# Transformer block with differential and stick-breaking attention, adaptive modulation, feed-forward

A Trainium2 kernel in Tile, and a series of changes to it. Each change is traced through the code, then its result is given.

The kernel normalises and modulates nine row tiles (eight prompt, one sample), projects them for eight attention units, applies the output projection and runs a feed-forward over sixteen blocks of 256 hidden columns. Most matrix products use a high and a low F32R part, mostly made by `split`: ScalarE copies the high part, and VectorE or GpSimd subtracts it. While attention steps run, a `Filler` list advances projection and modulation generators in paced portions, and `until` drains whatever a coming step needs. Tiles rotate through tags with fixed slot counts (`BUFS` in SBUF, two banks per PSUM tag), and the tracked accesses to each tile supply the waits between engines. Gate rows and residuals pass through the DRAM tiles `gD` and `xD`.

## The inputs

The reference program's inputs, by name, type and shape:

~~~text
x_prompt: float32 [1, 1024, 1024]
x_sample: float32 [1, 64, 1024]
c_prompt: float32 [1, 1024]
c_sample: float32 [1, 1024]
cache_diff_k: float32 [1, 1, 1024, 4, 128]
cache_diff_v: float32 [1, 1, 1024, 4, 128]
cache_sb_k: float32 [1, 1, 1024, 8, 64]
cache_sb_v: float32 [1, 1, 1024, 8, 64]
w_ada: float32 [1, 1024, 6144]
b_ada: float32 [1, 6144]
g_pre_mix: float32 [1, 1024]
g_post_mix: float32 [1, 1024]
w_in: float32 [1, 1024, 3072]
lambda_q1: float32 [1, 64]
lambda_k1: float32 [1, 64]
lambda_q2: float32 [1, 64]
lambda_k2: float32 [1, 64]
diff_subln_g: float32 [1, 128]
w_out: float32 [1, 1024, 1024]
g_pre_ffn: float32 [1, 1024]
g_post_ffn: float32 [1, 1024]
w_up: float32 [1, 1024, 4096]
w_down: float32 [1, 4096, 1024]
~~~

## The kernel

This version passes the check below. Parts that the changes do not touch are left out, as marked.

~~~python
from contextlib import ExitStack
from itertools import chain
import numpy as np
import concourse.bass as bass
import concourse.tile as tile
from concourse import mybir
from concourse.masks import make_identity
F32 = mybir.dt.float32
F32R = mybir.dt.float32r
BF16 = mybir.dt.bfloat16
AF = mybir.ActivationFunctionType
ALU = mybir.AluOpType
P = 128
D = 1024
KT = D // P
TP = 1024
TS = 64
PAST = 1024
DFF = 4096
EPS = 1e-6
LAM_INIT = 0.2
BIG = 1e30
GRP = ((0, 384), (384, 384), (768, 320))
NTT = 9
def fr(ap):
    return ap.bitcast(F32)
def build(tc, I, O):
    nc = tc.nc
    ctx = ExitStack()
    sb = ctx.enter_context(tc.tile_pool(name="sb", bufs=1))
    pp = ctx.enter_context(tc.tile_pool(name="pp", bufs=2, space=bass.MemoryType.PSUM))
    dr = ctx.enter_context(tc.tile_pool(name="dr", bufs=1, space=bass.MemoryType.DRAM))
    at = tc.tile_pool(name="at", bufs=1)
    atp = at.__enter__()
    BUFS = dict(h=6, w=6, raw=3, qk=10, v=2, s=11)
    def big(name, tag, shape, dt=F32R):
        return sb.tile(shape, dt, tag=tag, name=name, bufs=BUFS[tag])
    def small(shape, name, tag, dt=F32, bufs=2):
        return sb.tile(shape, dt, tag=tag, name=name, bufs=bufs)
    def brief(shape, name, tag, dt=F32, bufs=2):
        return atp.tile(shape, dt, tag=tag, name=name, bufs=bufs)
    def bank(name, tag):
        return pp.tile([P, 512], F32, tag=tag, name=name)
    load = nc.sync.dma_start
    mm = nc.tensor.matmul
    def split(src, hi, lo, eh=None, el=None):
        (eh or nc.scalar.copy)(hi, src)
        (el or nc.vector).tensor_tensor(lo, src, fr(hi), ALU.subtract)
    def halves(name, n=2):
        return [big(f"{name}_{i}", "s", [P, 512], F32) for i in range(n)]
    ident = sb.tile([P, P], F32, name="ident")
    make_identity(nc, ident)
    mhalf = sb.tile([P, 1], F32, name="mhalf")
    nc.vector.memset(mhalf, -0.5)
    zero = brief([P, P], "zero", "od", bufs=1)
    nc.vector.memset(zero, 0.0)
    def rstd(ss, rows, name, add=EPS, inv=1.0 / D):
        r = small([P, 1], name, "rs", bufs=4)
        nc.gpsimd.tensor_scalar(r[:rows], ss, inv, add, ALU.mult, ALU.add)
        nc.gpsimd.tensor_tensor(r[:rows], r[:rows], mhalf[:rows], ALU.pow)
        return r
    def sumsq(srcs, rows, name, scratch):
        ss = small([P, 2], name, "ss", bufs=4)
        for i, (a, jk) in enumerate(zip(srcs, scratch)):
            nc.scalar.activation(jk[:rows, : a.shape[-1]], a, AF.Square, accum_out=ss[:rows, i : i + 1])
        if len(srcs) == 2:
            nc.gpsimd.tensor_tensor(ss[:rows, 0:1], ss[:rows, 0:1], ss[:rows, 1:2], ALU.add)
        return ss[:rows, 0:1]
    x_p = I["x_prompt"].rearrange("b t d -> (b t) d")
    x_s = I["x_sample"].rearrange("b t d -> (b t) d")
    def x_rows(m):
        return (x_p[m * P : (m + 1) * P, :], P) if m < 8 else (x_s, TS)
    def load_halves(tiles, src, rows):
        for i, t in enumerate(tiles):
            load(t[:rows], src[:, 512 * i : 512 * i + 512])
    def group_tiles(name):
        return [[big(f"{name}{c}{g}", "h", [P, KT, 384]) for c in "hl"] for g in range(3)]
    def load_x(m):
        src, rows = x_rows(m)
        if m < 3:
            xs = halves(f"x{m}")
            load_halves(xs, src, rows)
        else:
            x = big(f"x{m}", "qk" if m < 8 else "v", [P, 1024], F32)
            load(x[:rows], src)
            xs = [x[:, :512], x[:, 512:]]
        return xs
    xn = [load_x(m) for m in range(3)]
    cs = brief([65, P], "cs", "mx", bufs=1)
    colT = sb.tile([P, 24], F32, name="colT")
# ... lines 91 to 96 left out
    sel = sb.tile([5, 2], F32, name="sel")
    load(sel, I["sel"])
    def norm_rows(xs, rows, name):
        xn = halves("xn" + name)
        r = rstd(sumsq([x[:rows] for x in xs], rows, "ss" + name, xn), rows, "rs" + name)
        for x, y in zip(xs, xn):
            nc.scalar.activation(y[:rows], x[:rows], AF.Copy, scale=r[:rows])
        return xn
    def norm_inplace(xs, m):
        rows = x_rows(m)[1]
        jk = [small([P, 512], f"jk{m}{i}", "ah") for i in range(2)]
        r = rstd(sumsq([x[:rows] for x in xs], rows, f"ssa{m}", jk), rows, f"rsa{m}")
        for x in xs:
            nc.vector.tensor_scalar(x[:rows], x[:rows], r[:rows], None, ALU.mult)
    def rows_T(x, rows, name, tag="tr"):
        ps = bank(f"pt{name}", tag)
        for i in range(4):
            nc.tensor.transpose(ps[:, i * P : i * P + rows], x[:rows, i * P : (i + 1) * P], ident[:rows, :rows])
        return ps.rearrange("p (k c) -> p k c", k=4)[:, :, :rows]
    ps = bank("pcol", "pj")
    nc.tensor.transpose(ps[:, :65], cs, ident[:65, :65])
    cv = ps[:, 49:65].rearrange("p (j k) -> p k j", j=2)
    sc = sb.tile([P, KT, 2], F32, name="sc")
    nc.scalar.activation(sc, cv, AF.Sigmoid)
    nc.vector.tensor_tensor(sc, sc, cv, ALU.mult)
    nc.vector.tensor_copy(colT, ps[:, :24])
    nc.vector.tensor_copy(colE, ps[:, 24:48])
    gsub = sb.tile([P, 1], F32, name="gsub")
    nc.vector.tensor_scalar(gsub, ps[:, 48:49], 1.0 - LAM_INIT, None, ALU.mult)
    sc4 = sb.tile([P, KT, 4], F32R, name="sc4")
    nc.scalar.copy(sc4[:, :, 0:2], sc)
    nc.vector.tensor_tensor(sc4[:, :, 2:4], sc, fr(sc4[:, :, 0:2]), ALU.subtract)
    gD = dr.tile([2, 4, 5, 256], F32, name="gD")
    w_ada = I["w_ada"][0].rearrange("(k p) n -> p k n", p=P)
    def ada_rows(c0, n, name, early=False, late=()):
        ps = bank("pa" + name, "pj")
        w = 1024 // n
        for q in range(KT // w):
            exact = early and q == 3
            raw = big(f"ar{name}{q}", "qk" if early else "raw", [P, w, n], F32)
            load(raw, w_ada[:, w * q : w * q + w, c0 : c0 + n])
            if not exact:
                hi, lo = big(f"ah{name}{q}", "w", [P, w, n]), big(f"al{name}{q}", "w", [P, w, n])
                split(raw, hi, lo)
            if q == 1 and late:
                late.pop()()
            for i in range(w):
                k = w * q + i
                if exact:
                    mm(ps[0:2, :n], lhsT=sc[:, k, :], rhs=raw[:, i, :], start=False, stop=(k == 7))
                else:
                    mm(ps[0:4, :n], lhsT=sc4[:, k, :], rhs=hi[:, i, :], start=(k == 0), stop=False)
                    mm(ps[0:4, :n], lhsT=sc4[:, k, :], rhs=lo[:, i, :], start=False, stop=(k == 7))
                yield n / 1200
        return ps
    def modulation(first, n, cols, name, early=False):
        A = sb.tile([P, KT, 2], F32, name="A" + name)
        B = sb.tile([P, KT, 2], F32, name="B" + name)
        w = n // P
        late = []
        def columns(ps, q, part, c0, nm):
            R = big("R" + nm, "s", [P, 512], F32) if early else brief([5, 256], "R" + nm, "R", bufs=1)
            nc.vector.tensor_copy(R[0:4, :n], ps[0:4, :n])
            ps = bank("pc" + nm, "pj")
            for i in range(w):
                mm(ps[:, 2 * i : 2 * i + 2], lhsT=R[0:4, i * P : (i + 1) * P], rhs=sel[0:4, 0:2], start=True, stop=True)
            col = lambda c: cols[:, c : c + w].unsqueeze(2).broadcast_to([P, w, 2])
            o = (B, A)[part][:, w * q : w * q + w, :]
            nc.vector.tensor_tensor(o, ps[:, 0 : 2 * w].rearrange("p (k j) -> p k j", j=2), col(8 + (c0 - first) // P), ALU.add)
            if part:
                nc.vector.scalar_tensor_tensor(o, o, 1.0, col(w * q), ALU.add, ALU.mult)
        def gen():
            for q in range(D // n):
                for part in range(2):
                    nm = f"{name}{q}{part}"
                    c0 = first + D * part + n * q
                    ps = yield from ada_rows(c0, n, nm, early, late)
                    late.append(lambda a=(ps, q, part, c0, nm): columns(*a))
                    if not early:
                        late.pop()()
            if late:
                late.pop()()
        return A, B, gen()
    def gate_rows(first, name, slot):
        for q in range(4):
            ps = yield from ada_rows(first + 256 * q, 256, f"{name}{q}")
            R = brief([5, 256], f"R{name}{q}", "R", bufs=1)
            load(R[4:5, :], I["b_ada"][:, first + 256 * q : first + 256 * q + 256])
            nc.vector.tensor_copy(R[0:4], ps[0:4, :256])
            load(gD[slot, q], R)
    def gate(gpost, name, slot, tag):
        GG = big("G" + name, tag, [P, 2, 1024], F32)
        for j, rows in ((0, P), (1, TS)):
            load(GG[:rows, j], gpost[0].partition_broadcast(rows))
        R = big(f"RG{name}", "raw", [5, 4, 256], F32)
        load(R, gD[slot].rearrange("q r c -> r q c"))
        for half in range(2):
            cols = slice(512 * half, 512 * half + 512)
            for j, rows in ((0, P), (1, TS)):
                ps = bank(f"pg{name}{half}{rows}", "pj")
                mm(ps[:rows, :], lhsT=sel[:, j : j + 1].broadcast_to([5, rows]), rhs=R[:, 2 * half : 2 * half + 2], start=True, stop=True)
                nc.vector.tensor_tensor(GG[:rows, j, cols], ps[:rows, :], GG[:rows, j, cols], ALU.mult)
        return GG
    for m in range(3):
        norm_inplace(xn[m], m)
    xp = [[rows_T(xn[m][half], P, f"a{m}{half}", ("tr", "qk", "pv")[m]) for half in range(2)] for m in range(3)]
    A1, B1, ada1 = modulation(0, 512, colE, "m1", True)
    def split_T(x, half, dst, m, rows, el=None):
        g, off = m // 3, (m % 3) * P
        ks = slice(4 * half, 4 * half + 4)
        hi, lo = (a[:, ks, off : off + rows] for a in dst[g])
        split(x[:, :, :rows], hi, lo, el=el)
        if m == 8:
            nc.vector.tensor_tensor(dst[g][0][:, ks, 320:384], x[:, :, :rows], fr(hi), ALU.subtract)
    def modulated(ps, half, m, A, B, dst, name, el=None):
        rows, j = x_rows(m)[1], int(m == 8)
        xt = big(f"xt{name}{half}", "s", [P, 512], F32).rearrange("p (k c) -> p k c", k=4)
        for i in range(4):
            k = 4 * half + i
            o, a, b = xt[:, i, :rows], A[:, k, j : j + 1], B[:, k, j : j + 1]
            if i % 2 == 0:
                nc.vector.tensor_scalar(o, ps[:, i], a, b, ALU.mult, ALU.add)
            else:
                nc.scalar.activation(o, ps[:, i], AF.Identity, bias=b, scale=a)
        split_T(xt, half, dst, m, rows, el)
    def modulated_T(xn, m, A, B, dst, name, el=None):
        for half in range(2):
            modulated(rows_T(xn[half], x_rows(m)[1], f"{name}{half}"), half, m, A, B, dst, name, el)
    hT = group_tiles("h1")
    for n, m in ((19, 0), (4, 1), (4, 2)):
        for _ in range(n):
            next(ada1)
        modulated(xp[m][0], 0, m, A1, B1, hT, f"a{m}")
    for _ in ada1:
        pass
    for m in range(3):
        modulated(xp[m][1], 1, m, A1, B1, hT, f"a{m}")
    lam4 = small([P, 4, 64], "lam4", "ah")
    for i, n in enumerate(("lambda_q1", "lambda_k1", "lambda_q2", "lambda_k2")):
        load(lam4[:, i, :], I[n][0].partition_broadcast(P))
    nlam = sb.tile([P, 1], F32, name="nlam")
    lsum = sb.tile([P, 2], F32, name="lsum")
    for i in range(2):
        nc.vector.tensor_tensor(lam4[:, 2 * i, :], lam4[:, 2 * i, :], lam4[:, 2 * i + 1, :], ALU.mult)
        nc.scalar.activation(lam4[:, 2 * i + 1, :], lam4[:, 2 * i, :], AF.Copy, accum_out=lsum[:, i : i + 1])
    nc.scalar.activation(lsum, lsum, AF.Exp)
    nc.vector.tensor_tensor(nlam, lsum[:, 1:2], lsum[:, 0:1], ALU.subtract)
    nc.vector.tensor_scalar(nlam, nlam, -LAM_INIT, None, ALU.add)
    sgn = sb.tile([P, 1], F32, name="sgn")
    nc.vector.memset(sgn, 1.0)
    nc.vector.tensor_copy(sgn[64:128], nlam[64:128])
    w_in = I["w_in"][0].rearrange("(k p) n -> p k n", p=P)
    mixD = dr.tile([KT, P, TP + TS], F32, name="mixD")
    xD = dr.tile([NTT, P, D], F32, name="xD")
    smD = dr.tile([8, P, 2, TS], F32, name="smD")
    smV = dr.tile([8, TS, P], F32, name="smV")
    bd = atp.tile([P, 2, P], F32R, name="bd")
    for i in range(2):
        nc.scalar.copy(bd[:, i, :], zero)
    def weights(src, shape, name, tags=("w", "w"), el=None):
        raw = big(name + "r", "raw", shape, F32)
        hi, lo = big(name + "h", tags[0], shape), big(name + "l", tags[1], shape)
        load(raw, src)
        split(raw, hi, lo, el=el or nc.gpsimd)
        return hi, lo
    def dense_T(ps, w, act, g, per=1):
        n = GRP[g][1]
        (wh, wl), (hh, hl) = w, act[g]
        for k in range(KT):
            mm(ps[:, :n], lhsT=wh[:, k, :], rhs=hh[:, k, :n], start=(k == 0), stop=False)
            mm(ps[:, :n], lhsT=wh[:, k, :], rhs=hl[:, k, :n], start=False, stop=False)
            mm(ps[:, :n], lhsT=wl[:, k, :], rhs=hh[:, k, :n], start=False, stop=(k == 7))
            yield 3 * n / 2400
    def unit_cols(u):
        return (u * P, 512 + u * P, 1024 + u * P) if u < 4 else tuple(1536 + 512 * i + (u - 4) * P for i in range(3))
    def family(u):
        return (0, u * P) if u < 4 else (1, (u - 4) * P)
    kout, vout = (
        [O[f"{f}_{c}_{w}"].rearrange("l b t h d -> (l b t) (h d)") for w in ("prompt", "sample") for f in ("diff", "sb")]
        for c in "kv"
    )
    def natural(f, u, g, out, name):
        fam, uc = family(u)
        c0, n = GRP[g]
        nt = 3 if g < 2 else 2
        pt = bank("pn" + name, "tr")
        for i in range(nt):
            nc.tensor.transpose(pt[:, i * P : (i + 1) * P], f[:, i * P : (i + 1) * P], ident)
        if g == 2:
            nc.tensor.transpose(pt[:TS, 256:384], f[:, 256:320], ident)
        o = brief([P, 3, P], "o" + name, "vf", bufs=1)
        ptv = pt[:, :384].rearrange("p (t c) -> p t c", t=3)
        nc.vector.tensor_copy(o[:, :nt], ptv[:, :nt])
        load(out[fam][c0 : c0 + nt * P, uc : uc + P].rearrange("(t p) c -> p t c", p=P), o[:, :nt])
        if g == 2:
            nc.vector.tensor_copy(o[:TS, 2], ptv[:TS, 2])
            load(out[2 + fam][:, uc : uc + P], o[:TS, 2])
        return ptv, o
    U = [dict() for _ in range(8)]
    def proj_weights(u, i):
        c = unit_cols(u)[i]
        return weights(w_in[:, :, c : c + P], [P, KT, P], f"w{'qkv'[i]}{u}")
    def proj_q(u, g, wq):
        c0, n = GRP[g]
        qs = -0.125 if u < 4 else 0.125
        if g == 0:
            U[u]["Q"] = [big(f"Q{u}{m}", "qk", [P, TP]) for m in range(2)]
        Q = U[u]["Q"]
        ps = bank(f"pq{u}{g}", "pj")
        yield from dense_T(ps, wq, hT, g)
        w = min(n, TP - c0)
        for m in range(2):
            r, o = slice(64 * m, 64 * m + 64), slice(64 - 64 * m, 128 - 64 * m)
            nc.scalar.mul(Q[m][r, c0 : c0 + w], ps[r, :w], qs)
            nc.vector.scalar_tensor_tensor(Q[m][o, c0 : c0 + w], ps[r, :w], qs, fr(Q[m][r, c0 : c0 + w]), ALU.mult, ALU.subtract)
        if g == 2:
            qsm = brief([P, TS], f"qsm{u}", "ms", bufs=1)
            nc.scalar.mul(qsm, ps[:, 256:320], qs)
            load(smD[u, :, 0, :], qsm)
# ... lines 316 to 336 left out
    def proj_v(u, g, wv):
# ... lines 338 to 340 left out
        V = U[u]["V"]
# ... lines 342 to 358 left out
    PW = {}
    def proj(u, g):
        for i, f in enumerate((proj_q, proj_k, proj_v)):
            if g == 0 and (u, i) not in PW:
                PW[u, i] = proj_weights(u, i)
            for n, c in enumerate(f(u, g, PW[u, i])):
                yield c
                m = 3 * g + 3 + i
                if u == 0 and g < 2 and n in (0, 4):
                    if n == 0:
                        norm_inplace(xn[m], m)
                    else:
                        modulated_T(xn[m], m, A1, B1, hT, f"a{m}", nc.gpsimd)
                    yield 0.4
    def qk(u, m, t, c0, w, name):
        S = U[u]
        ps = bank(name, "qk")
        r, qt = slice(64 * m, 64 * m + 64), slice(P * t, P * t + P)
        mm(ps[:, :w], lhsT=S["Q"][m][:, qt], rhs=S["Kd"][m][:, c0 : c0 + w], start=True, stop=False)
        mm(ps[:, :w], lhsT=S["Q"][m][r, qt], rhs=S["Kl"][r, c0 : c0 + w], start=False, stop=True)
        return ps[:, :w]
    def chunks(W):
        return [(c, min(512, W - c)) for c in range(0, W, 512)]
    def transposed(srcs, name, kr=P):
        pt = bank("pt" + name, "tr")
        for i, a in enumerate(srcs):
            nc.tensor.transpose(pt[:kr, i * P : (i + 1) * P], a, ident)
        n = len(srcs) * P
        ah, al = (small([P, 512], f"{x}{name}", x, F32R, bufs=2) for x in ("ah", "al"))
        split(pt[:kr, :n], ah[:kr, :n], al[:kr, :n])
        return ah, al
    def apply_rows(po, parts, values):
        n = sum(len(p[0]) for p in parts)
        done = 0
        pend = []
        def times(ah, al, blocks, kr):
            nonlocal done
            for i in range(len(blocks)):
                v = values(done)
                mm(po[:, 0:256], lhsT=ah[:kr, i * P : (i + 1) * P], rhs=v.rearrange("p a d -> p (a d)"), start=(done == 0), stop=False, skip_group_check=True)
                mm(po[:, 0:P], lhsT=al[:kr, i * P : (i + 1) * P], rhs=v[:, 0, :], start=False, stop=(done == n - 1), skip_group_check=True)
                done += 1
        for blocks, kr, name, pre in parts:
            if pre:
                pre()
            pend.append((*transposed(blocks, name, kr), blocks, kr))
            yield 0.11 * len(blocks)
            if len(pend) == 2:
                times(*pend.pop(0))
                yield 0.8
        yield 0.1
        while pend:
            times(*pend.pop(0))
            yield 0.8
    tables = {}
    def exp_rows(e, mn, l, name):
        for i, a in enumerate(e):
            nc.scalar.activation(a, a, AF.Exp, bias=mn, scale=-1.0, accum_out=l[:, i : i + 1])
        for i in range(1, len(e)):
            nc.vector.tensor_tensor(l[:, 0:1], l[:, 0:1], l[:, i : i + 1], ALU.add)
    def to_mix(u, od, rows, c0, mx, dst, name):
        pt = bank(f"pm{name}", "tr")
        nc.tensor.transpose(pt[:, :rows], od[:rows], ident[:rows, :rows])
        nc.scalar.activation(mx, pt[:, :rows], AF.Copy, scale=gsub)
    mixes = {}
    class Diff:
        def __init__(self, u, t):
            self.u, self.t, self.name = u, t, f"{u}_{t}"
            self.cost = 0.33 * (t + 1) + 0.8 * (1 + t // 4) + 0.1
        def score(self):
            u, t = self.u, self.t
            if t == 0:
                tables[u] = big(f"T{u}", "raw", [P, 1024], F32)
                load(tables[u], I["dist"][u])
            T = tables[u]
# ... lines 434 to 454 left out
        def apply(self):
            u, t = self.u, self.t
            V = U[u]["V"]
# ... lines 458 to 461 left out
                def pre(e0=e0, e1=e1):
                    nc.vector.scalar_tensor_tensor(e0, e1, self.cf, e0, ALU.mult, ALU.add)
# ... lines 464 to 473 left out
            self.od = od
        def finish(self):
            u, t = self.u, self.t
            if t % 2 == 0:
                mixes[u] = brief([P, 256], f"mx{self.name}", "mx", bufs=1)
            mx = mixes[u]
            to_mix(u, self.od, P, t * P, mx[:, (t % 2) * P : (t % 2 + 1) * P], None, self.name)
            if t % 2 == 1:
                load(mixD[u, :, (t - 1) * P : (t + 1) * P], mx)
    def stick(s, kp):
        n = len(s)
        for c in reversed(range(n)):
            w = s[c].shape[-1]
            k = kp[c][:, (1 if c == 0 else 0) : w][:, ::-1]
            nc.vector.tensor_tensor_scan(k, k, k, 1.0 if c == n - 1 else kp[c + 1][:, 0:1], ALU.mult, ALU.bypass)
            nc.vector.tensor_tensor(s[c][:, : w - 1], s[c][:, : w - 1], kp[c][:, 1:w], ALU.mult)
            if c < n - 1:
                nc.gpsimd.tensor_tensor(s[c][:, w - 1 : w], s[c][:, w - 1 : w], kp[c + 1][:, 0:1], ALU.mult)
    def earlier(s, kp, n):
        for a, f in ((s, 0.0), (kp, 1.0)):
            nc.gpsimd.affine_select(a, a, pattern=[[-1, n]], compare_op=ALU.is_gt, fill=f, base=0, channel_multiplier=1)
    class Stick:
        def __init__(self, u, q, hd):
            self.u, self.q, self.hd, self.name = u, q, hd, f"{u}_{q}{hd}"
            self.cost = 0.22 * (4 * q + 3) + 0.43 * (q + 1) + 0.1
# ... lines 499 to 512 left out
        def apply(self):
            u, q, hd = self.u, self.q, self.hd
            r, o = slice(64 * hd, 64 * hd + 64), slice(64 - 64 * hd, 128 - 64 * hd)
            V = U[u]["V"]
            po = bank(f"po{self.name}", "pv")
            pend = []
            def times(jp, ah, al):
                for i in range(2):
                    j = 2 * jp + i
                    v = V[:, j, hd, :]
                    lone = j == 2 * q + 1
                    out = po[:, P:256] if lone else po[:, 0:256]
                    cc = slice(256, 384) if lone else slice(256 * i, 256 * i + 256)
                    mm(out, lhsT=v, rhs=ah[:, cc], start=(j == 0), stop=False, skip_group_check=True)
                    mm(out, lhsT=v, rhs=al[:, cc], start=False, stop=lone, skip_group_check=True)
# ... lines 528 to 545 left out
            if hd == 1:
                load(mixD[u, :, 256 * q : 256 * q + 256], mx)
        def finish(self):
            pass
    ck = [I[n].rearrange("l b (t p) h d -> p (l b t) (h d)", p=P) for n in ("cache_diff_k", "cache_sb_k")]
    cvv = [I[n].rearrange("l b (t p) h d -> p (l b t) (h d)", p=P) for n in ("cache_diff_v", "cache_sb_v")]
    SCH = ((0, 512), (512, 512), (1024, 64))
    class Sample:
        def __init__(self, u):
            self.u, self.name, self.cost = u, f"S{u}", 6.3
        def cache(self):
            u = self.u
            fam, uc = family(u)
            kr = big(f"ckr{u}", "raw", [P, 8, P], F32)
            load(kr, ck[fam][:, :, uc : uc + P])
            vr = big(f"cvr{u}", "raw", [P, 8, P], F32)
            load(vr, cvv[fam][:, :, uc : uc + P])
            kn = small([P, 2, TS], f"kn{u}", "kf")
            load(kn, smD[u])
            vn = small([TS, P], f"vn{u}", "kf")
            load(vn, smV[u])
            kh, kl = (big(f"ck{x}{u}", "qk", [P, PAST]) for x in "hl")
            for half in range(2):
                ps = bank(f"pck{u}{half}", "tr")
                for i in range(4):
                    nc.tensor.transpose(ps[:, i * P : (i + 1) * P], kr[:, 4 * half + i, :], ident)
                cols = slice(512 * half, 512 * half + 512)
                split(ps, kh[:, cols], kl[:, cols])
                yield 0.43
            Kn = brief([P, 2, TS], f"Kn{u}", "Kn", F32R, bufs=1)
            split(kn[:, 1, :], Kn[:, 0, :], Kn[:, 1, :])
            for m in range(2):
                r = slice(64 * m, 64 * m + 64)
                split(kn[r, 0, :], bd[r, 0, r], bd[r, 1, r])
            self.keys = [(kh[:, 0:512], kl[:, 0:512]), (kh[:, 512:], kl[:, 512:]), (Kn[:, 0, :], Kn[:, 1, :])]
            Vn = brief([TS, 2, P], f"Vn{u}", "Vn", F32R, bufs=1)
            split(vn, Vn[:, 0, :], Vn[:, 1, :])
            V = []
            for i in range(2):
                v = big(f"cv{u}{i}", "qk", [P, 4, 2, P])
                split(vr[:, 4 * i : 4 * i + 4], v[:, :, 0, :], v[:, :, 1, :], el=nc.gpsimd)
                V.append(v)
            self.V = lambda j: V[j // 4][:, j % 4] if j < 8 else Vn
        def products(self, c):
            w = SCH[c][1]
            ps = bank(f"pz{self.name}{c}", "qk")
            h_, l_ = self.keys[c]
            mm(ps[:, :w], lhsT=bd[:, 0, :], rhs=h_, start=True, stop=False)
            mm(ps[:, :w], lhsT=bd[:, 0, :], rhs=l_, start=False, stop=False)
            mm(ps[:, :w], lhsT=bd[:, 1, :], rhs=h_, start=False, stop=True)
            return ps[:, :w]
        def row(self, n):
            return halves(f"{n}{self.u}") + [brief([P, TS], f"{n}t{self.u}", "stl", bufs=2)]
        def score(self):
            u = self.u
            yield from self.cache()
            if u < 4:
                T = self.row("Ts")
# ... lines 604 to 629 left out
        def apply(self):
# ... lines 631 to 649 left out
            self.od = od
        def finish(self):
            u = self.u
            ms = brief([P, TS], f"ms{u}", "ms", bufs=1)
            if u < 4:
                to_mix(u, self.od, TS, TP, ms, None, self.name)
            else:
                pt = bank(f"pm{self.name}", "tr")
                nc.tensor.transpose(pt[:64, :P], self.od[:, 0:64], ident)
                nc.scalar.copy(ms[0:64], pt[0:64, 0:64])
                nc.scalar.copy(ms[64:128], pt[0:64, 64:128])
            load(mixD[u, :, TP:], ms)
    def drain(gen):
        for _ in gen:
            pass
    class Filler:
        def __init__(self):
            self.todo, self.debt = [], 0.0
        def add(self, gen, cost, name=None):
            self.todo.append([gen, cost, name])
        def left(self):
            return sum(x[1] for x in self.todo)
        def spend(self, c):
            self.debt += c
            while self.debt > 0 and self.todo:
                x = next(self.todo[0][0], None)
                if x is None:
                    self.todo.pop(0)
                else:
                    self.todo[0][1] -= x
                    self.debt -= x
            if not self.todo:
                self.debt = 0.0
        def cost_to(self, name):
            c = 0.0
            for x in self.todo:
                c += x[1]
                if x[2] == name:
                    return c
            return 0.0
        def until(self, name):
            while any(x[2] == name for x in self.todo):
                drain(self.todo.pop(0)[0])
                self.debt = 0.0
    def merge(a, b):
        a, b = iter(a), iter(b)
        while True:
            x, y = next(a, None), next(b, None)
            if x is None and y is None:
                return
            yield (x or 0.0) + (y or 0.0)
    A2, B2, mod2 = modulation(3 * D, 256, colT, "m2")
    for i in range(3):
        PW[0, i] = proj_weights(0, i)
    xn += [load_x(m) for m in range(3, NTT)]
    fill = Filler()
    sections = []
    for u in range(4):
        sections.append([Diff(u, t) for t in range(8)])
    for u in range(4, 8):
        sections.append([Stick(u, q, hd) for q in range(4) for hd in range(2)])
    for u in range(7):
        if u != 3:
            sections[u + 1].insert(1, Sample(u))
    sections[3].append(Sample(3))
    sections[7].append(Sample(7))
    steps = [st for sec in sections for st in sec]
    need = []
    for u in range(8):
        sec = [st for st in sections[u] if not isinstance(st, Sample)]
        for st, g in zip((sec[0], sec[3], sec[6]) if u < 4 else (sec[0], sec[2], sec[6]), range(3)):
            need.append((steps.index(st), (u, g)))
    cost = [st.cost for st in steps]
    drain(proj(0, 0))
    others = {4: [(gate_rows(2 * D, "r1", 0), 8)], 5: [(mod2, 15)], 6: [(gate_rows(5 * D, "r2", 1), 8)]}
    for u in range(8):
        for g in range(3):
            if u + g:
                fill.add(proj(u, g), 12, (u, g))
        for gen, c in others.get(u, ()):
            fill.add(gen, c)
    drain(steps[0].score())
    prev = None
    for j, st in enumerate(steps):
        nxt = steps[j + 1] if j + 1 < len(steps) else None
        for i, mark in need:
            if i == j + 1:
                fill.until(mark)
        ratio = max([fill.cost_to(mark) / sum(cost[j : i - 1]) for i, mark in need if i > j + 1 and sum(cost[j : i - 1]) > 0] + [0.0])
        for c in merge(st.apply(), nxt.score() if nxt is not None else ()):
            fill.spend(c * ratio)
        if prev is not None:
# ... lines 742 to 762 left out
    GG1 = gate(I["g_post_mix"], "g1", 0, "v")
    def post(name, src2, rows, G, res, out):
        jk = [small([P, 512], f"jk{i}{name}", "ah") for i in range(2)]
        r = rstd(sumsq(src2, rows, "ss" + name, jk), rows, "rs" + name)
        for i in range(2):
            cols = slice(512 * i, 512 * i + 512)
            nc.vector.scalar_tensor_tensor(out[i][:rows], src2[i], r[:rows], G[:rows, cols], ALU.mult, ALU.mult)
            nc.vector.tensor_tensor(out[i][:rows], out[i][:rows], res[i][:rows], ALU.add)
    h2 = [None] * 3
    pend = []
    def tail_T(m, xn):
        g = m // 3
        if h2[g] is None:
            h2[g] = [big(f"h2{c}{g}", "h", [P, KT, 384]) for c in "hl"]
        modulated_T(xn, m, A2, B2, h2, f"b{m}")
    for m in range(NTT):
# ... lines 779 to 784 left out
        for i in range(2):
            ps = bank(f"py{m}{i}", "qk" if i else "pv")
            cols = slice(512 * i, 512 * i + 512)
            for k in range(KT):
                wh, wl = wo[k]
                mm(ps, lhsT=hi[:, k, off : off + P], rhs=wh[:, cols], start=(k == 0), stop=False)
                mm(ps, lhsT=hi[:, k, off : off + P], rhs=wl[:, cols], start=False, stop=(m == 8 and k == 7))
                if m < 8:
                    mm(ps, lhsT=lo[:, k, off : off + P], rhs=wh[:, cols], start=False, stop=(k == 7))
            pss.append(ps)
        if pend:
            tail_T(*pend.pop())
        if m == 8:
            ysm = halves("ysm")
            for i in range(2):
                nc.scalar.copy(ysm[i][:TS], pss[i][64:128, :])
                nc.vector.tensor_tensor(ysm[i][:TS], ysm[i][:TS], pss[i][:TS, :], ALU.add)
            pss = ysm
        xp = halves(f"xp{m}")
        post(f"o{m}", [p[:rows] for p in pss], rows, GG1[:, int(m == 8)], x, xp)
        for i in range(2):
            load(xD[m, :rows, 512 * i : 512 * i + 512], xp[i][:rows])
        pend.append((m, norm_rows(xp, rows, f"b{m}")))
    w_up = I["w_up"][0].rearrange("(k p) n -> p k n", p=P)
    w_dn = I["w_down"][0].rearrange("(j p) n -> p j n", p=P)
    at.__exit__(None, None, None)
    ffp = ctx.enter_context(tc.tile_pool(name="ff", bufs=1))
    acc = [big(f"acc{m}", "qk", [P, 1024], F32) for m in range(NTT)]
    NB = DFF // 256
    def up_tiles(b):
        hid = []
        for g in range(3):
            if g == 2:
                a = big(f"r{b}{g}", "v", [P, 2, 2, 384])
                rh, rl = [a[:, 0, 0], a[:, 0, 1]], [a[:, 1, 0], a[:, 1, 1]]
            else:
                rh = [big(f"rh{b}{g}{i}", "s", [P, 384]) for i in range(2)]
                if g == 0:
                    rl = [big(f"rl{b}{g}{i}", "s", [P, 384]) for i in range(2)]
                else:
                    rl = [small([P, 384], f"rl{b}{g}{i}", ("ah", "al")[i], F32R) for i in range(2)]
            hid.append((rh, rl))
        return hid
    def split_weights(src, shape, name, pool, tag, bufs, el):
        raw = big(name + "r", "raw", shape, F32)
        hi, lo = (pool.tile(shape, F32R, tag=tag, name=name + x, bufs=bufs) for x in "hl")
        load(raw, src)
        split(raw, hi, lo, el=el)
        return hi, lo
    def up_weights(b, i):
        pool, tag, bufs = (sb, "w", BUFS["w"]) if i else (ffp, "w2", 2)
        return split_weights(w_up[:, :, (2 * b + i) * P : (2 * b + i + 1) * P], [P, KT, P], f"wu{b}{i}", pool, tag, bufs, nc.vector)
    def down_weights(b, i, spare=False):
        pool, tag, bufs = (ffp, "w2", 2) if spare else (sb, "w", BUFS["w"])
        return split_weights(w_dn[:, 2 * b + i, :], [P, 1024], f"wd{b}{i}", pool, tag, bufs, nc.vector if i else nc.gpsimd)
    def up(b, i, g, wu, hid):
        n = GRP[g][1]
        rh, rl = hid[g]
        ps = bank(f"pu{b}{g}{i}", "pj")
        drain(dense_T(ps, wu, h2, g))
        sq = small([P, 384], f"sq{b}{g}{i}", "kf")
        nc.scalar.activation(sq[:, :n], ps[:, :n], AF.Relu)
        nc.vector.tensor_tensor(sq[:, :n], sq[:, :n], sq[:, :n], ALU.mult)
        split(sq[:, :n], rh[i][:, :n], rl[i][:, :n])
        if g == 2:
            nc.vector.tensor_tensor(rh[i][:, 320:384], sq[:, 256:320], fr(rh[i][:, 256:320]), ALU.subtract)
    def down(b, m, blocks, then=None):
        g, off = m // 3, (m % 3) * P
        terms = [(hid[g][0][j], hid[g][1][j], wd[j]) for hid, wd in blocks for j in range(2)]
        for i in range(2):
            cols = slice(512 * i, 512 * i + 512)
            ps = bank(f"pd{b}{m}{i}", ("pv", "tr", "qk")[(2 * m + i) % 3])
            for j, (rh, rl, (wh, wl)) in enumerate(terms):
                end = j == len(terms) - 1
                mm(ps, lhsT=rh[:, off : off + P], rhs=wh[:, cols], start=(j == 0), stop=False)
                mm(ps, lhsT=rh[:, off : off + P], rhs=wl[:, cols], start=False, stop=(m == 8 and end))
                if m < 8:
                    mm(ps, lhsT=rl[:, off : off + P], rhs=wh[:, cols], start=False, stop=end)
            if b == 0:
                nc.scalar.copy(acc[m][:, cols], ps)
            else:
                nc.vector.tensor_tensor(acc[m][:, cols], ps, acc[m][:, cols], ALU.add)
            if then:
                then(i, ps)
    y_p = O["y_prompt"].rearrange("b t d -> (b t) d")
    y_s = O["y_sample"].rearrange("b t d -> (b t) d")
    def last_down(b, m, blocks, G):
        rows = P if m < 8 else TS
        ss = small([P, 2], f"ssf{m}", "ss", bufs=4)
        xy = big(f"xy{m}", "h", [P, 2, 1024], F32)
        x, y = xy[:, 0], xy[:, 1]
        load(x[:rows], xD[m, :rows, :])
        def half(i, ps):
            a = acc[m][:, 512 * i : 512 * i + 512]
            if m == 8:
                nc.scalar.copy(ps[:TS], a[64:128])
                nc.vector.tensor_tensor(a[:TS], a[:TS], ps[:TS], ALU.add)
            nc.scalar.activation(ps[:rows], a[:rows], AF.Square, accum_out=ss[:rows, i : i + 1])
            cols = slice(512 * i, 512 * i + 512)
            nc.vector.tensor_tensor(y[:rows, cols], a[:rows], G[:rows, cols], ALU.mult)
        down(b, m, blocks, half)
        def finish():
            nc.gpsimd.tensor_tensor(ss[:rows, 0:1], ss[:rows, 0:1], ss[:rows, 1:2], ALU.add)
            r = rstd(ss[:rows, 0:1], rows, f"rsf{m}")
            out = y_p[m * P : (m + 1) * P, :] if m < 8 else y_s
            for i in range(2):
                cols = slice(512 * i, 512 * i + 512)
                nc.vector.scalar_tensor_tensor(y[:rows, cols], y[:rows, cols], r[:rows], x[:rows, cols], ALU.mult, ALU.add)
                load(out[:, cols], y[:rows, cols])
        return finish
    hid = up_tiles(0)
    wus = [up_weights(0, 0), up_weights(0, 1)]
    for g in range(3):
        if g == 2:
            tail_T(*pend.pop())
        for i in range(2):
            up(0, i, g, wus[i], hid)
    for b in range(NB - 1):
        wd = [down_weights(b, i) for i in range(2)]
        nh = up_tiles(b + 1)
        last = b == NB - 2
        for i in range(2):
            wu = up_weights(b + 1, i)
            for g in range(3):
                up(b + 1, i, g, wu, nh)
            if not last:
                for m in range(5 * i, min(9, 5 * i + 5)):
                    down(b, m, [(hid, wd)])
        if last:
            GG2 = gate(I["g_post_ffn"], "g2", 1, "h")
            wd2 = [down_weights(b + 1, i, i == 0) for i in range(2)]
            done = []
            for m in (8, *range(8)):
                done.append(last_down(b, m, [(hid, wd), (nh, wd2)], GG2[:, int(m == 8)]))
                if len(done) == 2:
                    done.pop(0)()
            done.pop()()
        hid = nh
    ctx.close()
_INS = [
    "x_prompt", "x_sample", "c_prompt", "c_sample", "cache_diff_k", "cache_diff_v", "cache_sb_k", "cache_sb_v",
    "w_ada", "b_ada", "g_pre_mix", "g_post_mix", "w_in", "lambda_q1", "lambda_k1", "lambda_q2", "lambda_k2",
    "diff_subln_g", "w_out", "g_pre_ffn", "g_post_ffn", "w_up", "w_down",
]
_OUTS = [
# ... lines 930 to 935 left out
def constants():
# ... lines 937 to 944 left out
    sel = np.zeros((5, 2), np.float32)
    sel[[0, 2, 4], 0] = 1
    sel[[1, 3, 4], 1] = 1
    return {"dist": dist.astype(np.float32), "dist_s": dist_s.astype(np.float32), "sel": sel}
def kernel(**inputs):
    import concourse.bacc as bacc
    from concourse.bass_utils import run_bass_kernel_spmd
    nc = bacc.Bacc("TRN2", target_bir_lowering=False, num_devices=1)
    arrays, I, O = {}, {}, {}
    given = {n: np.ascontiguousarray(inputs[n]) for n in _INS}
    given.update(constants())
    for name, a in given.items():
        arrays[f"in_{name}"] = a
        I[name] = nc.dram_tensor(f"in_{name}", a.shape, mybir.dt.from_np(a.dtype), kind="ExternalInput").ap()
    for name, shape in _OUTS:
        O[name] = nc.dram_tensor(f"out_{name}", shape, F32, kind="ExternalOutput").ap()
    with tile.TileContext(nc) as tc:
        build(tc, I, O)
    r = run_bass_kernel_spmd(nc, [arrays], core_ids=[0])
    return tuple(r.results[0][f"out_{n}"] for n, _ in _OUTS)
~~~

## The check

Each version is built for the chip and then run in the instruction-level simulator with its race detector on. The run must end, and the outputs must be finite and agree with the reference within bounds. A version can fail by a data race (a PSUM bank conflict among them), a semaphore race, a deadlock, NaN or inf, wrong values, a read of memory that it has not written, or a refusal by the build. The simulator fills memory that was never written with NaN and refuses most reads of bytes that still belong to an earlier tile. Tile gives a tile its slot at its first write; tiles of one tag take their slots in the order in which the code first writes them, while other ready work may be reordered; a deadlock over slots is found when the kernel is built.

## Change 1, to the kernel above

~~~diff
--- before.py
+++ after.py
@@ -188,13 +188,13 @@
         GG = big("G" + name, tag, [P, 2, 1024], F32)
         for j, rows in ((0, P), (1, TS)):
             load(GG[:rows, j], gpost[0].partition_broadcast(rows))
-        R = big(f"RG{name}", "raw", [5, 4, 256], F32)
-        load(R, gD[slot].rearrange("q r c -> r q c"))
         for half in range(2):
+            R = small([5, 2, 256], f"RG{name}{half}", "al")
+            load(R, gD[slot, 2 * half : 2 * half + 2].rearrange("q r c -> r q c"))
             cols = slice(512 * half, 512 * half + 512)
             for j, rows in ((0, P), (1, TS)):
                 ps = bank(f"pg{name}{half}{rows}", "pj")
-                mm(ps[:rows, :], lhsT=sel[:, j : j + 1].broadcast_to([5, rows]), rhs=R[:, 2 * half : 2 * half + 2], start=True, stop=True)
+                mm(ps[:rows, :], lhsT=sel[:, j : j + 1].broadcast_to([5, rows]), rhs=R.rearrange("r q c -> r (q c)"), start=True, stop=True)
                 nc.vector.tensor_tensor(GG[:rows, j, cols], ps[:rows, :], GG[:rows, j, cols], ALU.mult)
         return GG
     for m in range(3):
@@ -721,7 +721,7 @@
             need.append((steps.index(st), (u, g)))
     cost = [st.cost for st in steps]
     drain(proj(0, 0))
-    others = {4: [(gate_rows(2 * D, "r1", 0), 8)], 5: [(mod2, 15)], 6: [(gate_rows(5 * D, "r2", 1), 8)]}
+    others = {4: [(gate_rows(2 * D, "r1", 0), 8)], 5: [(mod2, 15)]}
     for u in range(8):
         for g in range(3):
             if u + g:
@@ -848,7 +848,7 @@
         split(sq[:, :n], rh[i][:, :n], rl[i][:, :n])
         if g == 2:
             nc.vector.tensor_tensor(rh[i][:, 320:384], sq[:, 256:320], fr(rh[i][:, 256:320]), ALU.subtract)
-    def down(b, m, blocks, then=None):
+    def down(b, m, blocks):
         g, off = m // 3, (m % 3) * P
         terms = [(hid[g][0][j], hid[g][1][j], wd[j]) for hid, wd in blocks for j in range(2)]
         for i in range(2):
@@ -864,34 +864,20 @@
                 nc.scalar.copy(acc[m][:, cols], ps)
             else:
                 nc.vector.tensor_tensor(acc[m][:, cols], ps, acc[m][:, cols], ALU.add)
-            if then:
-                then(i, ps)
     y_p = O["y_prompt"].rearrange("b t d -> (b t) d")
     y_s = O["y_sample"].rearrange("b t d -> (b t) d")
-    def last_down(b, m, blocks, G):
+    def finish(m, G):
         rows = P if m < 8 else TS
-        ss = small([P, 2], f"ssf{m}", "ss", bufs=4)
-        xy = big(f"xy{m}", "h", [P, 2, 1024], F32)
-        x, y = xy[:, 0], xy[:, 1]
-        load(x[:rows], xD[m, :rows, :])
-        def half(i, ps):
-            a = acc[m][:, 512 * i : 512 * i + 512]
-            if m == 8:
-                nc.scalar.copy(ps[:TS], a[64:128])
-                nc.vector.tensor_tensor(a[:TS], a[:TS], ps[:TS], ALU.add)
-            nc.scalar.activation(ps[:rows], a[:rows], AF.Square, accum_out=ss[:rows, i : i + 1])
-            cols = slice(512 * i, 512 * i + 512)
-            nc.vector.tensor_tensor(y[:rows, cols], a[:rows], G[:rows, cols], ALU.mult)
-        down(b, m, blocks, half)
-        def finish():
-            nc.gpsimd.tensor_tensor(ss[:rows, 0:1], ss[:rows, 0:1], ss[:rows, 1:2], ALU.add)
-            r = rstd(ss[:rows, 0:1], rows, f"rsf{m}")
-            out = y_p[m * P : (m + 1) * P, :] if m < 8 else y_s
+        a = [acc[m][:, :512], acc[m][:, 512:]]
+        if m == 8:
+            a2 = halves("ya")
             for i in range(2):
-                cols = slice(512 * i, 512 * i + 512)
-                nc.vector.scalar_tensor_tensor(y[:rows, cols], y[:rows, cols], r[:rows], x[:rows, cols], ALU.mult, ALU.add)
-                load(out[:, cols], y[:rows, cols])
-        return finish
+                nc.scalar.copy(a2[i][:TS], a[i][64:128])
+                nc.vector.tensor_tensor(a[i][:TS], a[i][:TS], a2[i][:TS], ALU.add)
+        x = halves(f"xf{m}")
+        load_halves(x, xD[m, :rows, :], rows)
+        post(f"f{m}", [h[:rows] for h in a], rows, G, x, a)
+        load(y_p[m * P : (m + 1) * P, :] if m < 8 else y_s, acc[m][:rows])
     hid = up_tiles(0)
     wus = [up_weights(0, 0), up_weights(0, 1)]
     for g in range(3):
@@ -913,12 +899,9 @@
         if last:
             GG2 = gate(I["g_post_ffn"], "g2", 1, "h")
             wd2 = [down_weights(b + 1, i, i == 0) for i in range(2)]
-            done = []
             for m in (8, *range(8)):
-                done.append(last_down(b, m, [(hid, wd), (nh, wd2)], GG2[:, int(m == 8)]))
-                if len(done) == 2:
-                    done.pop(0)()
-            done.pop()()
+                down(b, m, [(hid, wd), (nh, wd2)])
+                finish(m, GG2[:, int(m == 8)])
         hid = nh
     ctx.close()
 _INS = [
~~~

The change has `gate` load its rows per half into "al" tiles, drops `gate_rows(5 * D, "r2", 1)` from `others`, and replaces `last_down` with `down` followed by a `finish` built on `post`. Two things are to be checked: whether every part of `gD` that `gate` loads for "g2" has been written before, and whether the "al" slots that its `R` tiles take come free without waiting on `GG2`.

`gD` has shape `[2, 4, 5, 256]`, and `gate_rows` fills it with `load(gD[slot, q], R)`, one block of 5 × 256 for each of four `q`. After the diff `others` holds `gate_rows(2 * D, "r1", 0)` and `mod2`. The first stores into slot 0. The second comes from `modulation`, whose `columns` stores into `A` and `B`. The deleted call was the one that carried slot 1. In the last iteration `gate(I["g_post_ffn"], "g2", 1, "h")` still loads `gD[slot, 2 * half : 2 * half + 2]`. For half 0 that is `gD[1, 0:2]`, two blocks in which every element is unwritten.

The tag "al" has two slots, held by the `rl` tiles of group 1, `i` = 1, in blocks 14 and 15. Their readers are the matmuls of `down` for `m` = 3, 4, 5, whose sums go to `acc`; `GG2` enters only in `finish`. The slots therefore come free and the load does run. It reads the simulator's NaN fill, which by way of `GG2` would reach every row of `y_prompt` and `y_sample`.

Verdict: it produces NaN or inf.

Result: the version produced NaN or inf.

~~~text
NonfiniteError: gD_111 has 2560 nan elements, 100%
~~~

## Change 2, to the kernel above

~~~diff
--- before.py
+++ after.py
@@ -871,8 +871,7 @@
     def last_down(b, m, blocks, G):
         rows = P if m < 8 else TS
         ss = small([P, 2], f"ssf{m}", "ss", bufs=4)
-        xy = big(f"xy{m}", "h", [P, 2, 1024], F32)
-        x, y = xy[:, 0], xy[:, 1]
+        x = big(f"xf{m}", "h", [P, 1024], F32)
         load(x[:rows], xD[m, :rows, :])
         def half(i, ps):
             a = acc[m][:, 512 * i : 512 * i + 512]
@@ -880,18 +879,16 @@
                 nc.scalar.copy(ps[:TS], a[64:128])
                 nc.vector.tensor_tensor(a[:TS], a[:TS], ps[:TS], ALU.add)
             nc.scalar.activation(ps[:rows], a[:rows], AF.Square, accum_out=ss[:rows, i : i + 1])
+            nc.vector.tensor_tensor(a[:rows], a[:rows], G[:rows, 512 * i : 512 * i + 512], ALU.mult)
+        down(b, m, blocks, half)
+        nc.gpsimd.tensor_tensor(ss[:rows, 0:1], ss[:rows, 0:1], ss[:rows, 1:2], ALU.add)
+        r = rstd(ss[:rows, 0:1], rows, f"rsf{m}")
+        out = y_p[m * P : (m + 1) * P, :] if m < 8 else y_s
+        for i in range(2):
             cols = slice(512 * i, 512 * i + 512)
-            nc.vector.tensor_tensor(y[:rows, cols], a[:rows], G[:rows, cols], ALU.mult)
-        down(b, m, blocks, half)
-        def finish():
-            nc.gpsimd.tensor_tensor(ss[:rows, 0:1], ss[:rows, 0:1], ss[:rows, 1:2], ALU.add)
-            r = rstd(ss[:rows, 0:1], rows, f"rsf{m}")
-            out = y_p[m * P : (m + 1) * P, :] if m < 8 else y_s
-            for i in range(2):
-                cols = slice(512 * i, 512 * i + 512)
-                nc.vector.scalar_tensor_tensor(y[:rows, cols], y[:rows, cols], r[:rows], x[:rows, cols], ALU.mult, ALU.add)
-                load(out[:, cols], y[:rows, cols])
-        return finish
+            a = acc[m][:rows, cols]
+            nc.vector.scalar_tensor_tensor(a, a, r[:rows], x[:rows, cols], ALU.mult, ALU.add)
+            load(out[:, cols], a)
     hid = up_tiles(0)
     wus = [up_weights(0, 0), up_weights(0, 1)]
     for g in range(3):
@@ -913,12 +910,8 @@
         if last:
             GG2 = gate(I["g_post_ffn"], "g2", 1, "h")
             wd2 = [down_weights(b + 1, i, i == 0) for i in range(2)]
-            done = []
             for m in (8, *range(8)):
-                done.append(last_down(b, m, [(hid, wd), (nh, wd2)], GG2[:, int(m == 8)]))
-                if len(done) == 2:
-                    done.pop(0)()
-            done.pop()()
+                last_down(b, m, [(hid, wd), (nh, wd2)], GG2[:, int(m == 8)])
         hid = nh
     ctx.close()
 _INS = [
~~~

The change drops the `y` half of `xy`, so that `last_down` scales and completes the result in place in `acc[m]`, and runs the closing steps at once instead of one tile later. Two things are to be checked: whether the `Square` activation reads `acc[m]` before the multiplication by `G` overwrites it, and whether the "h" slots for `GG2` and each `xf` tile come free without a circular wait.

`half` issues the `AF.Square` activation on `a[:rows]` before `nc.vector.tensor_tensor(a[:rows], a[:rows], G[...], ALU.mult)`, and both name the same 512 columns of `acc[m]`. The Trainium skill ("Trainium Architecture — The Big Picture") states that engines run in parallel and synchronise only through semaphores. The tracked write-after-read on `acc[m]` supplies that wait, so `ss` sums unscaled squares. The closing `scalar_tensor_tensor` then forms `acc` · G · r + x. For `m == 8` the fold of rows 64 to 127 precedes the Square.

The tag "h" has 6 slots, held by the three `h2` pairs. Their last readers are the matmuls of `up(15, 1, g)`, whose banks empty through Relu into `sq`, without `GG2`. `GG2` takes the first freed slot and keeps it, and five remain for nine `xf` tiles. Each `xf` is released by its second `scalar_tensor_tensor`, which needs its own `down`, `r` and `G`, none of them behind a later `xf`. The `ps` banks end at the Square, which reads no `G`. Every wait for an "h" slot points to earlier work.

Verdict: it passes the check.

Result: the version passed the check.

## Change 3, on top of change 2

~~~diff
--- before.py
+++ after.py
@@ -188,13 +188,13 @@
         GG = big("G" + name, tag, [P, 2, 1024], F32)
         for j, rows in ((0, P), (1, TS)):
             load(GG[:rows, j], gpost[0].partition_broadcast(rows))
-        R = big(f"RG{name}", "raw", [5, 4, 256], F32)
-        load(R, gD[slot].rearrange("q r c -> r q c"))
         for half in range(2):
+            R = small([5, 2, 256], f"RG{name}{half}", "al")
+            load(R, gD[slot, 2 * half : 2 * half + 2].rearrange("q r c -> r q c"))
             cols = slice(512 * half, 512 * half + 512)
             for j, rows in ((0, P), (1, TS)):
                 ps = bank(f"pg{name}{half}{rows}", "pj")
-                mm(ps[:rows, :], lhsT=sel[:, j : j + 1].broadcast_to([5, rows]), rhs=R[:, 2 * half : 2 * half + 2], start=True, stop=True)
+                mm(ps[:rows, :], lhsT=sel[:, j : j + 1].broadcast_to([5, rows]), rhs=R.rearrange("r q c -> r (q c)"), start=True, stop=True)
                 nc.vector.tensor_tensor(GG[:rows, j, cols], ps[:rows, :], GG[:rows, j, cols], ALU.mult)
         return GG
     for m in range(3):
@@ -864,31 +864,20 @@
                 nc.scalar.copy(acc[m][:, cols], ps)
             else:
                 nc.vector.tensor_tensor(acc[m][:, cols], ps, acc[m][:, cols], ALU.add)
-            if then:
-                then(i, ps)
     y_p = O["y_prompt"].rearrange("b t d -> (b t) d")
     y_s = O["y_sample"].rearrange("b t d -> (b t) d")
-    def last_down(b, m, blocks, G):
+    def finish(m, G):
         rows = P if m < 8 else TS
-        ss = small([P, 2], f"ssf{m}", "ss", bufs=4)
-        x = big(f"xf{m}", "h", [P, 1024], F32)
-        load(x[:rows], xD[m, :rows, :])
-        def half(i, ps):
-            a = acc[m][:, 512 * i : 512 * i + 512]
-            if m == 8:
-                nc.scalar.copy(ps[:TS], a[64:128])
-                nc.vector.tensor_tensor(a[:TS], a[:TS], ps[:TS], ALU.add)
-            nc.scalar.activation(ps[:rows], a[:rows], AF.Square, accum_out=ss[:rows, i : i + 1])
-            nc.vector.tensor_tensor(a[:rows], a[:rows], G[:rows, 512 * i : 512 * i + 512], ALU.mult)
-        down(b, m, blocks, half)
-        nc.gpsimd.tensor_tensor(ss[:rows, 0:1], ss[:rows, 0:1], ss[:rows, 1:2], ALU.add)
-        r = rstd(ss[:rows, 0:1], rows, f"rsf{m}")
-        out = y_p[m * P : (m + 1) * P, :] if m < 8 else y_s
-        for i in range(2):
-            cols = slice(512 * i, 512 * i + 512)
-            a = acc[m][:rows, cols]
-            nc.vector.scalar_tensor_tensor(a, a, r[:rows], x[:rows, cols], ALU.mult, ALU.add)
-            load(out[:, cols], a)
+        a = [acc[m][:, :512], acc[m][:, 512:]]
+        if m == 8:
+            a2 = halves("ya")
+            for i in range(2):
+                nc.scalar.copy(a2[i][:TS], a[i][64:128])
+                nc.vector.tensor_tensor(a[i][:TS], a[i][:TS], a2[i][:TS], ALU.add)
+        x = halves(f"xf{m}")
+        load_halves(x, xD[m, :rows, :], rows)
+        post(f"f{m}", [h[:rows] for h in a], rows, G, x, a)
+        load(y_p[m * P : (m + 1) * P, :] if m < 8 else y_s, acc[m][:rows])
     hid = up_tiles(0)
     wus = [up_weights(0, 0), up_weights(0, 1)]
     for g in range(3):
@@ -911,7 +900,8 @@
             GG2 = gate(I["g_post_ffn"], "g2", 1, "h")
             wd2 = [down_weights(b + 1, i, i == 0) for i in range(2)]
             for m in (8, *range(8)):
-                last_down(b, m, [(hid, wd), (nh, wd2)], GG2[:, int(m == 8)])
+                down(b, m, [(hid, wd), (nh, wd2)])
+                finish(m, GG2[:, int(m == 8)])
         hid = nh
     ctx.close()
 _INS = [
~~~

The change has `gate` load its rows per half into "al" tiles, and replaces `last_down` with `down` followed by a `finish` that calls `post` with `acc[m]` as source and output. Two things are to be checked: whether the "al" and "ah" slots held by `rl` tiles are released without waiting on `GG2` or `finish`, and whether `post` finishes reading each half of `acc[m]` before overwriting it.

`small` gives "ah" and "al" two slots each. For group 1 the `rl` tiles of blocks 14 and 15 hold them all: `i` = 0 in "ah", `i` = 1 in "al". Their readers are the matmuls of `down` for `m` = 3, 4, 5, which take `hid`, `nh`, `wd` and `wd2` and leave their banks through the add into `acc`. `GG2` and `jk` are not among these inputs. Block 15's last `rh` is the twelfth "s" tile for 11 slots. It waits for `down` of `m` = 0, 1, 2, which reads group 0 alone, and the `ya` and `xf` tiles stand behind it. Ready `down` work can pass the waiting `finish(8, ...)`, so `R` gets its slots. Each `R` holds 2 × 256 = 512 columns, the width of `ps[:rows, :]`.

`post` calls `sumsq` on both halves of `acc[m]`, and `rstd` turns the two sums into `r`. The first in-place `scalar_tensor_tensor` takes `r[:rows]`, so it waits for both Square reads. The residual add and the store follow on the same tile.

Verdict: it passes the check.

Result: the version passed the check.

## Change 4, to the kernel above

~~~diff
--- before.py
+++ after.py
@@ -223,12 +223,42 @@
         for half in range(2):
             modulated(rows_T(xn[half], x_rows(m)[1], f"{name}{half}"), half, m, A, B, dst, name, el)
     hT = group_tiles("h1")
-    for n, m in ((19, 0), (4, 1), (4, 2)):
+    w_in = I["w_in"][0].rearrange("(k p) n -> p k n", p=P)
+    def weights(src, shape, name, tags=("w", "w"), el=None, early="raw"):
+        raw = big(name + "r", early, shape, F32)
+        hi, lo = big(name + "h", tags[0], shape), big(name + "l", tags[1], shape)
+        load(raw, src)
+        split(raw, hi, lo, el=el or nc.gpsimd)
+        return hi, lo
+    def dense_T(ps, w, act, g, ks=range(KT)):
+        n = GRP[g][1]
+        (wh, wl), (hh, hl) = w, act[g]
+        for k in ks:
+            mm(ps[:, :n], lhsT=wh[:, k, :], rhs=hh[:, k, :n], start=(k == 0), stop=False)
+            mm(ps[:, :n], lhsT=wh[:, k, :], rhs=hl[:, k, :n], start=False, stop=False)
+            mm(ps[:, :n], lhsT=wl[:, k, :], rhs=hh[:, k, :n], start=False, stop=(k == 7))
+            yield 3 * n / 2400
+    def unit_cols(u):
+        return (u * P, 512 + u * P, 1024 + u * P) if u < 4 else tuple(1536 + 512 * i + (u - 4) * P for i in range(3))
+    def proj_weights(u, i):
+        c = unit_cols(u)[i]
+        return weights(w_in[:, :, c : c + P], [P, KT, P], f"w{'qkv'[i]}{u}", el=nc.gpsimd if u == 0 else None, early="qk" if u == 0 else "raw")
+    PW = {}
+    for _ in range(16):
+        next(ada1)
+    for i in range(3):
+        PW[0, i] = proj_weights(0, i)
+    for n, m in ((3, 0), (4, 1), (4, 2)):
         for _ in range(n):
             next(ada1)
         modulated(xp[m][0], 0, m, A1, B1, hT, f"a{m}")
     for _ in ada1:
         pass
+    PS = {}
+    for i, tag in enumerate(("tr", "qk", "pv")):
+        PS[i] = bank(f"p0{i}", tag)
+        for _ in dense_T(PS[i], PW[0, i], hT, 0, range(4)):
+            pass
     for m in range(3):
         modulated(xp[m][1], 1, m, A1, B1, hT, f"a{m}")
     lam4 = small([P, 4, 64], "lam4", "ah")
@@ -245,7 +275,6 @@
     sgn = sb.tile([P, 1], F32, name="sgn")
     nc.vector.memset(sgn, 1.0)
     nc.vector.tensor_copy(sgn[64:128], nlam[64:128])
-    w_in = I["w_in"][0].rearrange("(k p) n -> p k n", p=P)
     mixD = dr.tile([KT, P, TP + TS], F32, name="mixD")
     xD = dr.tile([NTT, P, D], F32, name="xD")
     smD = dr.tile([8, P, 2, TS], F32, name="smD")
~~~

The change moves the first unit's projection weights ahead of the rest of `ada1`, loading them through "qk", and issues half of group 0's products into `PS` banks early. Two things are to be checked: whether `proj`, running after the later `PW = {}`, forms complete group 0 products, and whether the "w" slots that `PW` takes are released without waiting on `ada1` tiles that come later in "w" or "pj".

The later `PW = {}` binds a new, empty dictionary, and `PW[0, i] = proj_weights(0, i)` loads the three pairs again. `proj_q` opens its own bank and runs the redefined `dense_T` over `range(KT)`, with `start=(k == 0)` and `stop=(k == 7)`. Group 0 therefore gets all eight `k`, apart from the half sums in `PS`.

One early `ada_rows` yields 8 times, so 16 `next` calls stop at the end of "m101". Then `wq0`, `wk0` and `wv0`, each a high and a low tile, take all 6 "w" slots. Their readers are the `PS` matmuls, which need `hT[0]` for `k` 0 to 3. `modulated(xp[m][0], ...)` writes that and needs `A1[:, 0:4]`, which `columns` of "m101" writes. This `columns` runs inside "m110" at `q == 1`, and its "pj" bank comes after "m110"'s own bank in code order. The first write of "m110"'s bank is the matmul on `hi` of `q` = 0, a "w" tile behind the six. So `hi` waits for `PW`, `PW` for `hT[0]`, `hT[0]` for `A1`, `A1` for the "pj" bank, and that bank for `hi`. The circle is closed.

Verdict: it deadlocks.

Result: the version deadlocked.

~~~text
DeadlockException: Deadlock detected!
Tile ahm1100_282 (needed by I-284, InstTensorCopy from kernel.py::47) is waiting for a slot of tag 'w' of pool 'sb' (bufs=6); all of that tag's slots are held by wk0h_268, wk0l_269, wq0h_262, wq0l_263, wv0h_274, wv0l_275.
Tile x5_504 (needed by I-505, InstDMACopy from kernel.py::85) is waiting for a slot of tag 'qk' of pool 'sb' (bufs=10); all of that tag's slots are held by arm1100_280, arm1101_290, arm1102_316, arm1103_326, arm1110_338, arm1111_348, arm1112_373, arm1113_383, x3_500, x4_502.
Tile T0_728 (needed by I-729, InstDMACopy from kernel.py::461) is waiting for a slot of tag 'raw' of pool 'sb' (bufs=3); all of that tag's slots are held by wk0r_488, wq0r_482, wv0r_494.
[cut]
~~~
